# A change to a kernel

A Trainium2 kernel in raw Bass. Each change is traced through the code before it is run; then its result is given, and at the end why.

## The inputs

From the reference program:

~~~python
D_MODEL = 1024
BATCH = 1
SEQ = 256
DEPTH = 2
N_MEM = 256
HEAD_DIM = 64
EPS = 1e-6
MASK_VALUE = -1e9
LB_FLOOR = 1e-30
FOX_W = D_MODEL // 4
FOX_H = FOX_W // HEAD_DIM
FOX_BLOCK = 128
HG_W = D_MODEL // 4
HG_H = HG_W // HEAD_DIM
HG_K = HEAD_DIM
HG_V = HEAD_DIM
HG_CHUNK = 64
M2_W = D_MODEL // 2
M2_P = HEAD_DIM
M2_H = M2_W // M2_P
M2_G = 2
M2_N = 128
M2_CONV = 4
M2_CHUNK = 128
M2_CONV_CH = M2_W + 2 * M2_G * M2_N
D_MIX = FOX_W + HG_W + M2_W
IN_SPLITS = (FOX_W, FOX_W, FOX_W, FOX_H, HG_W, HG_W, HG_W, HG_W, M2_W, M2_CONV_CH, M2_H)
D_IN = 3 * FOX_W + FOX_H + 4 * HG_W + M2_W + M2_CONV_CH + M2_H
XA_H = 4
XA_D = D_MODEL // XA_H
D_FF = 128 * ((8 * D_MODEL // 3 + 127) // 128)
N_EXPERTS = 8
TOP_K = 2
MOE_BLOCK = 128
N_DENSE = (DEPTH + 1) // 2
N_MOE = DEPTH // 2
kernel_name = 'hybrid_fox_hgrn2_ssd_moe_trunk'
~~~

The reference program's inputs, by name, type and shape:

~~~text
x: float32 [1, 256, 1024]
mem: float32 [1, 256, 1024]
mix_norm_w: float32 [2, 1024]
w_in: float32 [2, 1024, 3340]
fox_f_bias: float32 [2, 4]
fox_norm_w: float32 [2, 256]
hg_lb_raw: float32 [2, 256]
hg_norm_w: float32 [2, 256]
m2_conv_w: float32 [2, 4, 1024]
m2_conv_b: float32 [2, 1024]
m2_dt_bias: float32 [2, 8]
m2_a_log: float32 [2, 8]
m2_d: float32 [2, 8]
m2_norm_w: float32 [2, 512]
w_out: float32 [2, 1024, 1024]
xa_norm_w: float32 [2, 1024]
xa_mem_norm_w: float32 [2, 1024]
xa_w_q: float32 [2, 1024, 1024]
xa_w_kv: float32 [2, 1024, 2048]
xa_w_o: float32 [2, 1024, 1024]
ffn_norm_w: float32 [2, 1024]
ffn_w1: float32 [1, 1024, 5632]
ffn_w2: float32 [1, 2816, 1024]
moe_router: float32 [1, 1024, 8]
moe_w1: float32 [1, 8, 1024, 5632]
moe_w2: float32 [1, 8, 2816, 1024]
final_norm_w: float32 [1024]
~~~

## The kernel

This version passes the check below. Parts that the changes do not touch are left out, as marked.

~~~python
from contextlib import ExitStack
import numpy as np
import concourse.bass as bass
from concourse import mybir
ALU = mybir.AluOpType
ACT = mybir.ActivationFunctionType
F32 = mybir.dt.float32
F32R = mybir.dt.float32r
U32 = mybir.dt.uint32
AX = mybir.AxisListType
P = 128
D = 1024
S = 256
NT = S // P
KT = D // P
# ... lines 16 to 18 left out
NE = 8
DH = 64
# ... lines 21 to 58 left out
for _name, _w in (("lb_raw", 4), ("router", KT * NE), ("final_w", D)):
# ... lines 60 to 83 left out
    for half in LEVELS:
# ... lines 85 to 87 left out
def build(nc, x, mem, par, con, lvl, lin_w, ffn_w, out):
    groups = []
    for layer in range(DEPTH):
# ... lines 91 to 98 left out
    def chunk0(layer, name=None):
# ... lines 100 to 104 left out
    def width(n):
        gate = [layer * (LIN_CHUNKS + FFN_CHUNKS) + CIDX["gate_small", c] for layer in range(DEPTH) for c in range(2)]
        return KT // 2 * GATES if n in gate else CW
    with ExitStack() as ctx:
# ... lines 109 to 123 left out
        xTh, xTl = sb("xTh", [P, KT, S], F32R), sb("xTl", [P, KT, S], F32R)
        mTh, mTl = sb("mTh", [P, KT * S], F32R), sb("mTl", [P, KT * S], F32R)
        memTh, memTl = (m.rearrange("p (k s) -> p k s", k=KT) for m in (mTh, mTl))
        xgh, xgl = (m.rearrange("p (k e s) -> p k e s", e=2, k=KT) for m in (mTh, mTl))
        kvX_at = -(-nc.sbuf_base // 32) * 32
        kvX = sb("kvX", [P, 4 * D])
        kX = kvX[:, 0:2 * D].rearrange("p (k s) -> p k s", k=KT)
# ... lines 131 to 151 left out
        def par_(name, layer=None):
# ... lines 153 to 188 left out
        qX = carve(0, KT, S)
# ... lines 190 to 206 left out
        router_parts = over("router_parts", 17440, KT * 2 * NE).rearrange("p (k a e) -> p k a e", a=2, e=NE)
# ... lines 208 to 239 left out
        pb = ctx.enter_context(nc.psum_tensor("pb", [P, 8, 512], F32))[:]
# ... lines 241 to 253 left out
        xT_hi = sem("xT_hi")
        xT_lo = sem("xT_lo")
# ... lines 256 to 356 left out
        def turn_no(layer, what):
            i = ("mix", "mem", "mixed", "xa", "ffn").index(what)
            return 24 * layer + 4 * i + (4 if layer and i else 0)
        def rows_no(layer, what):
            i = ("mix", "mem", "heads", "m2", "xa", "ffn").index(what)
            return 6 * layer + i + (1 if layer and i else 0)
        def turn_bank(no, b):
            return 4 + (b ^ 2 if no in (turn_no(0, "mixed"), turn_no(1, "mixed")) else b)
        def tile_bank(what, t, b):
            return 4 + b if t == 0 else b if what == "ffn" else 2 + b
        def bank(name, layer):
            return 2 * (GI[name, layer] % 2)
        block = ctx.enter_context(nc.Block())
        @block.sync
        def _(sp):
# ... lines 372 to 374 left out
            columns = PCOL["router"][0]
            sp.dma_start(params[:, 0:columns], par[:, 0:columns]).then_inc(first_in, 16)
            def load(n, src):
                if n >= RING:
                    sp.wait_ge(w_used, n - RING + 1)
                sp.dma_start(raw[:, n % RING, 0:width(n)], src[:, 0:width(n)]).then_inc(slot_loaded[n % RING], 16)
# ... lines 381 to 410 left out
        def _(pool):
            pool.wait_ge(first_in, 32)
            roots = [0]
            def root(cols):
                pool.wait_ge(ss_ready, roots[0] + 1)
                roots[0] += 1
                ss, rs = (v.rearrange("p (t c) -> p t c", c=10)[:, :, cols] for v in (ssq, rstd))
                n = NT * (cols.stop - cols.start)
# ... lines 419 to 456 left out
            for layer in range(DEPTH):
# ... lines 458 to 466 left out
                root(slice(0, 8))
                root(slice(8, 10))
# ... lines 469 to 473 left out
        def _(act):
            split, squares = [0], [0]
            def split_to(n):
                while split[0] <= min(n, MOE0 - 1):
# ... lines 478 to 481 left out
                    c = slice(0, width(m))
# ... lines 483 to 492 left out
            def square_tile(t, c=slice(0, D)):
# ... lines 494 to 502 left out
            def turn_out(no, dst, w, parts=range(4)):
                for b in parts:
# ... lines 505 to 509 left out
                    ins.then_inc(xT_hi, 1)
            def turn_out_tile(layer, what, w, t, parts=range(4)):
                for b in parts:
                    act.wait_ge(turned, turn_no(layer, what) + 4 * t + b + 1)
                    for i in range(2):
                        k = 2 * b + i
                        ins = nc.scalar.activation(xTh[:, k, t * P:(t + 1) * P],
                                                   pb[:, tile_bank(what, t, b), i * P:(i + 1) * P], ACT.Copy,
                                                   scale=w[:, k:k + 1])
                    ins.then_inc(xT_hi, 1)
            def take(name, layer, *ops):
                after(name, layer)
                projected(act, name, layer)
                b = bank(name, layer)
# ... lines 524 to 531 left out
            def cols(ap):
# ... lines 533 to 535 left out
            for layer in range(DEPTH):
                mix_w, gate0 = par_("mix_w", layer), chunk0(layer, PROJ[0][0])
                if layer == 0:
# ... lines 539 to 542 left out
                    turn_out(turn_no(layer, "mix"), xTh, mix_w, range(2))
                    split_to(gate0 + 1)
                    turn_out(turn_no(layer, "mix"), xTh, mix_w, range(2, 4))
                    act.dma_start(memrows, mem.rearrange("b (t p) d -> p (b t) d", p=P)).then_inc(mem_in, 16)
                else:
                    square_tile(0)
                    split_to(gate0 + 1)
                    turn_out_tile(layer, "mix", mix_w, 0, range(2))
                    square_tile(1)
                    turn_out_tile(layer, "mix", mix_w, 0, range(2, 4))
# ... lines 553 to 555 left out
                    turn_out_tile(layer, "mix", mix_w, 1)
# ... lines 557 to 559 left out
                if layer == 0:
                    act.wait_ge(tables_in, 32)
                    nc.scalar.activation(router_parts[:, :, 0, :], par_("router").rearrange("p (k e) -> p k e", e=NE),
# ... lines 563 to 565 left out
                take("hq_hf", layer, (cols(hqT), 0, 512, ACT.Silu, 1.0, 0), (cols(hfT), 0, 512, ACT.Copy, 1.0, 1))
                act.wait_ge(xn_ready, rows_no(layer, "mem") + 1)
                for dst, odd, at in ((Qf, 0, 64), (Qf, 1, 0), (Kf, 0, 96), (Kf, 1, 32)):
                    rows = slice(at, at + 32)
# ... lines 570 to 577 left out
                nc.scalar.activation(hr, cols(hfT), ACT.Exp, scale=-1.0).then_inc(hg_e, 1)
                after("fq_fk", layer)
                projected(act, "fq_fk", layer)
                for one, dst, scale in ((0, Qf, DH ** -0.5), (1, Kf, 1.0)):
                    src = pb[:, bank("fq_fk", layer) + one, :].rearrange("p (a s) -> p a s", a=FOX_H // 2)
                    for odd in range(2):
                        r = slice(DH * odd, DH * odd + DH)
                        ins = nc.scalar.activation(dst[r, odd:FOX_H:2, :], src[r], ACT.Copy, scale=scale)
                ins.then_inc(lin_act, 1)
                turn_out(turn_no(layer, "mem"), memTh, par_("mem_w", layer))
# ... lines 588 to 590 left out
                for dst, odd, at in ((Kf, 1, 0), (Qf, 1, 32), (Kf, 0, 64), (Qf, 0, 96)):
                    rows = slice(at, at + 32)
# ... lines 593 to 610 left out
                def take_xbc(i):
                    after(f"xbc{i}", layer)
                    projected(act, f"xbc{i}", layer)
                    for b in range(2):
                        ins = nc.scalar.activation(
                            xraw[:, 4 * i + 2 * b:4 * i + 2 * b + 2, 3:],
                            pb[:, bank(f"xbc{i}", layer) + b, :].rearrange("p (a s) -> p a s", a=2), ACT.Copy)
# ... lines 618 to 653 left out
                b = bank("z", layer)
# ... lines 655 to 668 left out
                turn_out(turn_no(layer, "mixed"), xTh, par_("out_w", layer), range(2))
                take("xv0", layer, (vX[:, :, 0:512], 0, 512, ACT.Copy, 1.0, None))
                turn_out(turn_no(layer, "mixed"), xTh, par_("out_w", layer), range(2, 4))
# ... lines 672 to 675 left out
                turn_out(turn_no(layer, "xa"), xTh, par_("xa_w", layer))
                take("xv1", layer, (vX[:, :, 512:1024], 0, 512, ACT.Copy, 1.0, None))
                def queries(i, c):
                    act.wait_ge(w_used, last_chunk(layer, f"xq{i}") + c)
                    k = 4 * i + 2 * c
                    nc.scalar.activation(qX[:, k:k + 2, :].rearrange("p a s -> p (a s)"),
                                         pb[:, bank(f"xq{i}", layer) + c, :], ACT.Copy,
# ... lines 683 to 694 left out
                def outputs_hi(i):
                    act.wait_ge(xa_o, 4 * layer + 2 * i + 2)
                    nc.scalar.activation(xTh[:, 4 * i:4 * i + 4, :].rearrange("p (b a) s -> p b (a s)", a=2),
# ... lines 698 to 722 left out
                for t in range(NT):
                    turn_out_tile(layer, "ffn", par_("ffn_w", layer), t)
# ... lines 725 to 735 left out
            for t in range(NT):
                if t:
                    act.wait_ge(xn_ready, rows_no(1, "ffn") + 1)
# ... lines 739 to 745 left out
            def experts(p):
# ... lines 747 to 781 left out
                            nc.scalar.activation(xsilu[:, j % 2, :], pb[:, j % 2, 0:S], ACT.Silu).then_inc(silu_ready, 1)
                            if j >= 1:
                                hidden_hi(act, j - 1, expert)
                            if j == 1 and e == 1:
                                selections_turned(pair + p * (NE // 2))
                        split_experts(W1_CHUNKS + 1 + HRING)
                        hidden_hi(act, NF // 2 - 1, expert)
                        if e == 1 and not last:
                            gathered_hi(pair + (p * (NE // 2) + 1), 0)
                            split_experts(W1_CHUNKS + 5 + HRING)
                            gathered_hi(pair + (p * (NE // 2) + 1), 1)
                        split_experts(FFN_CHUNKS - 1 + HRING)
                for phase in range(2):
                    gathered_hi(p * (NE // 2), phase, 6 - 2 * phase)
                act.wait_ge(routed_ok, 1)
                with act.Fori(0, NE // 2 - 1) as pair:
                    two_experts(pair, False)
                two_experts(NE // 2 - 1, True)
                if p == 0:
                    more = act.value_load(over_flag[0:1, :].bitcast(U32), min_val=0, max_val=1)
                act.wait_ge(last_half, p + 1)
                nc.scalar.activation(yh[:, 0:512], pb[:, 2, :], ACT.Copy).then_inc(last_hi, 1)
                act.wait_ge(w_used, (p + 1) * NE * FFN_CHUNKS + MOE0)
                nc.scalar.activation(yh[:, 512:D], pb[:, 3, :], ACT.Copy).then_inc(last_hi, 1)
                for half in range(2):
                    c = slice(half * 512, (half + 1) * 512)
                    for t in range(NT):
                        act.wait_ge(last_added, 4 * p + 2 * half + t + 1)
                        i = 2 * half + t
                        ins = nc.scalar.activation(xn[:, t, c], h[:, t, c], ACT.Square, scale=D ** -0.5,
                                                   accum_out=ssq[:, i:i + 1])
                ins.then_inc(sq_act, 1)
                return more if p == 0 else None
            def hidden_hi(eng, j, expert):
                eng.wait_ge(hid_turned, expert * (NF // 2) + (j + 1))
                nc.scalar.activation(xhTh[:, 2 * j:2 * j + 2, :],
                                     pb[:, 4 + j % 2, 0:2 * P].rearrange("p (f s) -> p f s", f=2),
                                     ACT.Copy).then_inc(hT_hi, 1)
            more = experts(0)
            with act.If(more):
                for c in range(HRING):
                    first_chunk(1, c)
                experts(1)
            act.wait_ge(fin_weighted, 1)
            act.wait_ge(rs_ready, 8 * DEPTH)
            nc.scalar.activation(xn[:, 1, :], xn[:, 1, :], ACT.Copy, scale=rstd[:, 1:2]).then_inc(fin_act, 1)
        @block.tensor
        def _(pe):
            ident = const("ident")
            upto, after, before, ones = const("upto"), const("after"), const("before"), const("ones")
            ones_after = consts[:, CCOL["ones"][0]:CCOL["ones"][0] + 2 * P]
            upto_ones = consts[:, CCOL["upto"][0]:CCOL["upto"][0] + 2 * P]
            pe.wait_ge(first_in, 32)
            for i in range(5):
                nc.tensor.matmul(pb[:, 2, 0:P], ident, ident, start=True, stop=True)
            def turn(no, rows, parts=range(4)):
                pe.wait_ge(xn_ready, rows + 1)
                for b in parts:
                    for i in range(2):
                        k = 2 * b + i
                        for t in range(NT):
                            mm = nc.tensor.transpose(pb[:, turn_bank(no, b), i * S + t * P:i * S + (t + 1) * P],
                                                     xn[:, t, k * P:(k + 1) * P], ident)
                    mm.then_inc(turned, 1)
            def turn_tile(layer, what, t):
                for b in range(4):
                    if what == "mix" and t and b >= 2:
                        pe.wait_ge(xT_lo, turn_no(layer, what) + b - 1)
                    for i in range(2):
                        k = 2 * b + i
                        mm = nc.tensor.matmul(pb[:, tile_bank(what, t, b), i * P:(i + 1) * P],
                                              h[:, t, k * P:(k + 1) * P], xn[:, t, 0:P], start=True, stop=True)
                    mm.then_inc(turned, 1)
            def split_product(o, lhs, rhs, first, last):
                (lh, ll), (rh, rl) = lhs, rhs
                nc.tensor.matmul(o, lh, rh, start=first, stop=False)
                nc.tensor.matmul(o, lh, rl, start=False, stop=False)
                return nc.tensor.matmul(o, ll, rh, start=False, stop=last)
            def parts(n):
                return whi[:, n % HRING, 0:width(n)], wlo[:, n % RING, 0:width(n)]
# ... lines 862 to 878 stand in the diff
            def project(name, layer, act_in, chunks=(0, 1), norm=None):
                g = GI[name, layer]
                prev = groups[g - 2]
                if 0 in chunks and g >= 2 and prev[0] != "w1":
                    pe.wait_ge(lin_dve if by_dve(prev) else lin_act, evac_count(prev))
                b = bank(name, layer)
                for c in chunks:
                    n = layer * (LIN_CHUNKS + FFN_CHUNKS) + CIDX[name, c]
                    pe.wait_ge(lo_ready, n + 1)
# ... lines 888 to 906 stand in the diff
                    mm.then_inc(w_used, 1)
            X, M = (xTh, xTl), (memTh, memTl)
            for layer in range(DEPTH):
                if layer == 0:
                    turn(turn_no(layer, "mix"), rows_no(layer, "mix"))
                    project("gate_small", layer, X, norm="mix")
                else:
                    pe.wait_ge(xn_ready, rows_no(layer, "mix") + 1)
                    turn_tile(layer, "mix", 0)
                    rows_product("gate_small", layer, X, 0, 0, norm="mix")
                    rows_product("gate_small", layer, X, 1, 0, norm="mix")
                    pe.wait_ge(xn_ready, rows_no(layer, "mix") + 2)
                    turn_tile(layer, "mix", 1)
                    rows_product("gate_small", layer, X, 0, 1, norm="mix")
                    rows_product("gate_small", layer, X, 1, 1, norm="mix")
                project("hq_hf", layer, X)
                project("fq_fk", layer, X)
                pe.wait_ge(tables_in, 32)
                turn(turn_no(layer, "mem"), rows_no(layer, "mem"))
                project("fv_hi", layer, X, (0,))
                pe.wait_ge(fox_w, layer + 1)
                pe.wait_ge(xT_lo, turn_no(layer, "mem") + 1)
                for a in range(FOX_H // 2):
                    o = pb[:, 4, a * S:(a + 1) * S]
                    nc.tensor.matmul(o[:, 0:P], Wf[:, 0, a, :], upto, start=True, stop=True)
                    nc.tensor.matmul(o[:, P:S], Wf[:, 0, a, :], ones, start=True, stop=False)
                    mm = nc.tensor.matmul(o[:, P:S], Wf[:, 1, a, :], upto, start=False, stop=True)
                mm.then_inc(fox_c, 1)
                project("fv_hi", layer, X, (1,))
                pe.wait_ge(lin_act, evac_count(("fq_fk", layer)))
                pe.wait_ge(fox_unit, layer + 1)
                pe.wait_ge(fox_rows, layer + 1)
                pe.wait_ge(xT_lo, turn_no(layer, "mem") + 4)
                for hd in range(FOX_H):
                    b = pb[:, 4 + hd, 0:3 * P]
                    nc.tensor.matmul(b[:, 0:P], Qf[:, hd, 0:P], Kf[:, hd, 0:P], start=True, stop=False)
                    nc.tensor.matmul(b[:, 0:P], ident, const("neg"), start=False, stop=True)
                    nc.tensor.matmul(b[:, P:3 * P], Qf[:, hd, P:S], Kf[:, hd, :], start=True, stop=False)
                    mm = nc.tensor.matmul(b[:, 2 * P:3 * P], ident, const("neg"), start=False, stop=True)
                mm.then_inc(fox_lg, 1)
                project("xbc0", layer, X, (0,))
                pe.wait_ge(fox_p, layer + 1)
                for hd in range(FOX_H):
                    for i in range(3):
                        n = 3 * hd + i
                        mm = nc.tensor.transpose(pb[:, 4 + n // 4, (n % 4) * P:(n % 4 + 1) * P],
                                                 Pf[:, hd, i * P:(i + 1) * P], ident)
                mm.then_inc(fox_pt, 1)
                pe.wait_ge(m2_w, layer + 1)
                for rnd in range(2):
                    o = pb[:, 7, rnd * S:(rnd + 1) * S]
                    nc.tensor.matmul(o[:, 0:P], Wm[:, 0, rnd, :], const("after"), start=True, stop=True)
                    mm = nc.tensor.matmul(o[:, P:S], Wm[:, 1, rnd, :], upto, start=True, stop=True)
                mm.then_inc(m2_c, 1)
                pe.wait_ge(lin_act, evac_count(("fv_hi", layer)))
                project("xbc0", layer, X, (1,))
                project("xbc1", layer, X, (0,))
                pe.wait_ge(m2_rows, layer + 1)
                pe.wait_ge(fox_ptc, layer + 1)
                for hd in range(FOX_H):
                    v = vtok[:, :, hd * DH:(hd + 1) * DH]
                    o = pb[:, 7, :].rearrange("p (t h d) -> p t h d", t=NT, h=FOX_H)
                    nc.tensor.matmul(o[:, 0, hd, :], PTf[:, hd, 0, :], v[:, 0, :], start=True, stop=True)
                    nc.tensor.matmul(o[:, 1, hd, :], PTf[:, hd, 1, :], v[:, 0, :], start=True, stop=False)
                    mm = nc.tensor.matmul(o[:, 1, hd, :], PTf[:, hd, 2, :], v[:, 1, :], start=False, stop=True)
                mm.then_inc(fox_o, 1)
                project("xbc1", layer, X, (1,))
                pe.wait_ge(fox_ok, layer + 1)
                for lv in range(NL):
                    n = layer * NL + lv
                    pe.wait_ge(hg_qk, n + 1)
                    if lv - 2 in WIDE:
                        pe.wait_ge(hg_wide, layer * len(WIDE) + lv - 2 - MASKED + 1)
                    elif lv >= 2:
                        pe.wait_ge(hg_sel, layer * (MASKED + 1) + lv - 1)
                    Q = (hqT.rearrange("p a s -> p (a s)") if lv == 0 else Ql[:, lv % 2, :])
                    K = (hk if lv == 0 else Kl[:, lv % 2, :])
                    b = 4 + 2 * (lv % 2)
                    for hd in range(HG_H):
                        r = slice(DH * (hd % 2), DH * (hd % 2) + DH)
# ... lines 987 to 998 left out
                    if lv in (1, 3):
                        project("z", layer, X, ((lv - 1) // 2,))
                project("xk0", layer, M, (0,))
                def segments(rnd):
                    for i in range(4):
                        r = slice(32 * i, 32 * i + 32)
                        nc.tensor.matmul(pb[:, 4 + i, 0:2 * P], Km[r, rnd, 0:P], Qm[r, rnd, :], start=True, stop=True)
                    for i in range(4):
                        r = slice(32 * i, 32 * i + 32)
# ... lines 1008 to 1014 left out
                for hd in range(HG_H):
                    v = vtok[:, :, 256 + hd * DH:256 + (hd + 1) * DH]
                    at = 4 * (hd % 2) + 2 * (hd // 2)
                    o = pb[:, bank("z", layer) + 1, :].rearrange("p (t h d) -> p t h d", t=NT, h=HG_H)
# ... lines 1019 to 1036 left out
                segments(1)
                pe.wait_ge(hg_ok, layer + 1)
                project("xk1", layer, M, (1,))
                pe.wait_ge(m2_m, 2 * layer + 2)
                for hd in range(M2_H):
                    xh, m = xcd[:, :, hd * DH:(hd + 1) * DH], Mm[hd // 4][:, hd % 4, :]
                    o = slice(hd * DH, (hd + 1) * DH)
                    nc.tensor.matmul(pb[:, 4, o], m[:, 0:P], xh[:, 0, :], start=True, stop=True)
                    nc.tensor.matmul(pb[:, 5, o], m[:, P:2 * P], xh[:, 0, :], start=True, stop=False)
                    mm = nc.tensor.matmul(pb[:, 5, o], m[:, 2 * P:3 * P], xh[:, 1, :], start=False, stop=True)
                mm.then_inc(m2_y, 1)
                turn(turn_no(layer, "mixed"), rows_no(layer, "heads"), range(2))
                project("xv0", layer, M)
                project("out0", layer, X, (0,), norm="mixed")
                turn(turn_no(layer, "mixed"), rows_no(layer, "m2"), range(2, 4))
                project("out1", layer, X, (0,))
                project("out0", layer, X, (1,), norm="mixed")
                project("out1", layer, X, (1,))
                project("xv1", layer, M)
                turn(turn_no(layer, "xa"), rows_no(layer, "xa"))
                project("xq0", layer, X, norm="xa")
                project("xq1", layer, X, (0,))
                def attend(hd):
                    if hd % 2:
                        pe.wait_ge(lin_act, evac_count((f"xq{hd // 2}", layer)))
                    else:
                        pe.wait_ge(q_half, 2 * layer + hd // 2 + 1)
                    for t in range(NT):
                        for k in range(2):
                            mm = nc.tensor.matmul(pb[:, 4 + hd, t * S:(t + 1) * S],
                                                  qX[:, 2 * hd + k, t * P:(t + 1) * P], kX[:, 2 * hd + k, :],
                                                  start=(k == 0), stop=(k == 1))
                    mm.then_inc(xa_lg, 1)
                def turn_weights(hd):
                    pe.wait_ge(xa_pn, 4 * layer + hd + 1)
                    for m in range(2):
                        for t in range(NT):
                            mm = nc.tensor.transpose(pb[:, 4 + hd, m * S + t * P:m * S + (t + 1) * P],
                                                     Px[:, 2 * hd + t, m * P:(m + 1) * P], ident)
                    mm.then_inc(xa_pt, 1)
                def weigh_values(hd):
                    pe.wait_ge((xa_pta, xa_ptd)[hd // 2], 2 * layer + hd % 2 + 1)
                    for k in range(2):
                        for m in range(2):
                            c = hd * 256 + k * P
                            mm = nc.tensor.matmul(pb[:, 4 + hd, k * S:(k + 1) * S], vX[:, m, c:c + P],
                                                  PTx[:, hd, m, :], start=(m == 0), stop=(m == 1))
                    mm.then_inc(xa_o, 1)
                attend(0)
                attend(1)
                project("xq1", layer, X, (1,))
                attend(2)
                turn_weights(0)
                turn_weights(1)
                attend(3)
                weigh_values(0)
                turn_weights(2)
                weigh_values(1)
                turn_weights(3)
                weigh_values(2)
                weigh_values(3)
                pe.wait_ge(xa_ol, 2 * layer + 1)
                project("xo0", layer, X, (0,))
                project("xo1", layer, X, (0,))
                pe.wait_ge(xa_ol, 2 * layer + 2)
                rows_product("xo0", layer, X, 1, 0)
                rows_product("xo1", layer, X, 1, 0).then_inc(tile0_done, 1)
                rows_product("xo0", layer, X, 1, 1)
                rows_product("xo1", layer, X, 1, 1)
                pe.wait_ge(xn_act, layer + 1)
                turn_tile(layer, "ffn", 0)
                pe.wait_ge(xn_ready, rows_no(layer, "ffn") + 1)
                turn_tile(layer, "ffn", 1)
                if layer == 0:
                    for j in range(NF // 2):
                        if j >= 2:
                            pe.wait_ge(g_ready, j - 1)
                        b = 4 + 2 * (j % 2)
                        for i in range(2):
                            n = chunk0(0) + 2 * j + i
# ... lines 1117 to 1125 stand in the diff
                            mm.then_inc(w_used, 1)
                    def second_product(c, t):
                        n = chunk0(0) + W1_CHUNKS + c
                        if t == 0:
                            pe.wait_ge(hT_lo, c + 1)
                            pe.wait_ge(lo_ready, n + 1)
                        w = [part.rearrange("p (k m) -> p k m", k=2) for part in parts(n)]
                        for k in range(2):
                            f = 2 * c + k
                            for half in range(2):
                                mm = split_product(pb[:, 2 * t + half, :],
                                                   [part[:, f, t * P:(t + 1) * P] for part in (hTh, hTl)],
                                                   [part[:, k, half * 512:(half + 1) * 512] for part in w],
                                                   f == 0, f == NF - 1)
                        if t == NT - 1:
                            mm.then_inc(w_used, 1)
                        return mm
                    for c in range(W2_CHUNKS - 2):
                        second_product(c, 0)
                        second_product(c, 1)
                    second_product(W2_CHUNKS - 2, 0)
                    second_product(W2_CHUNKS - 1, 0).then_inc(tile0_done, 1)
                    second_product(W2_CHUNKS - 2, 1)
                    second_product(W2_CHUNKS - 1, 1)
            def keep_going(n):
# ... lines 1151 to 1161 stand in the diff
                mm = nc.tensor.matmul(pb[:, 4, t * NE:(t + 1) * NE], lgT[0:2 * NE, t * P:(t + 1) * P],
                                      const("pair")[0:2 * NE, :], start=True, stop=True)
            mm.then_inc(rt_lg, 1)
            keep_going(8)
            pe.wait_ge(rank_tables, 1)
            pe.wait_ge(rt_sum, 1)
            nc.tensor.matmul(pb[:, 2, 0:NE], rank_before, routed_r[:, 0, :], start=True, stop=True)
            nc.tensor.matmul(pb[:, 2, NE:2 * NE], rank_ones, routed_r[:, 0, :], start=True, stop=False)
            nc.tensor.matmul(pb[:, 2, NE:2 * NE], rank_before, routed_r[:, 1, :], start=False,
                             stop=True).then_inc(rt_rank, 1)
            nc.tensor.matmul(pb[:, 3, 0:NE], rank_ones, routed_r[:, 0, :], start=True, stop=False)
            nc.tensor.matmul(pb[:, 3, 0:NE], rank_ones, routed_r[:, 1, :], start=False,
                             stop=True).then_inc(rt_rank, 1)
            def experts(p):
                def gather(pair, phase, b=6):
                    if phase == 0:
                        pe.wait_ge(sel_ready, pair + 1)
                    elif b == 6:
                        pe.wait_ge(xg_lo, pair * 4 + 2)
                    for k in range(4 * phase, 4 * phase + 4):
                        o = pb[:, b + k // 2 % 2, (k % 2) * S:(k % 2 + 1) * S]
                        for t in range(NT):
                            for i, part in enumerate((xnh, xnl)):
                                mm = nc.tensor.matmul(o, part[:, t, k * P:(k + 1) * P],
                                                      sel[:, t, :, :].rearrange("p e s -> p (e s)"),
                                                      start=(t + i == 0), stop=(t + i == NT))
                        if k % 2:
                            mm.then_inc(gathered, 1)
                def turn_selections():
                    for e in range(2):
                        for t in range(NT):
                            mm = nc.tensor.transpose(pb[:, 6, (2 * e + t) * P:(2 * e + t + 1) * P],
                                                     sel[:, t, e, :].bitcast(F32), ident)
                    mm.then_inc(selT_psum, 1)
                def spread_outputs(count, t, e):
                    if t == 0:
                        pe.wait_ge(y_lo, count + 1)
                    else:
                        pe.wait_ge(ffn_added, count * 2 + 1)
                    for half in range(2):
                        c = slice(half * 512, (half + 1) * 512)
                        nc.tensor.matmul(pb[:, 6 + half, :], selT[:, e, t * P:(t + 1) * P], yh[:, c], start=True, stop=False)
                        mm = nc.tensor.matmul(pb[:, 6 + half, :], selT[:, e, t * P:(t + 1) * P], yl[:, c],
                                              start=False, stop=True)
                    mm.then_inc(spread, 1)
                def two_experts(pair, last):
                    for e in range(2):
                        expert = pair * 2 + (e + p * NE)
                        lag = pair * 2 + (e + p * NE)
                        def turn_hidden(j):
                            pe.wait_ge(g_ready, expert * (NF // 2) + (NF // 2 + j + 1))
                            for i in range(2):
                                mm = nc.tensor.transpose(pb[:, 4 + j % 2, i * P:(i + 1) * P],
                                                         xgated[:, j % 2, i * P:(i + 1) * P], ident)
                            mm.then_inc(hid_turned, 1)
                        def ready(c):
                            pe.wait_ge(lo_ready, expert * FFN_CHUNKS + (MOE0 + c + 1))
                            n = MOE0 + e * FFN_CHUNKS + c
                            return whi[:, n % HRING, :], xlo_slots[(n - MOE0) % XRING]
                        for j in range(NF // 2):
                            pe.wait_ge(g_ready, expert * (NF // 2) + (NF // 2 + max(0, j - 1)))
                            for c in range(2):
                                if j == 0 and e == 0:
                                    pe.wait_ge(xg_lo, pair * 4 + (p * 2 * NE + 2 * c + 2))
                                w = [part.rearrange("p (k m) -> p k m", k=KT // 2) for part in ready(2 * j + c)]
                                for kk in range(KT // 2):
                                    k = c * (KT // 2) + kk
                                    mm = split_product(pb[:, j % 2, :], [part[:, k, e, :] for part in (xgh, xgl)],
                                                       [part[:, kk, :] for part in w], k == 0, k == KT - 1)
                                mm.then_inc(w_used, 1)
                            if j >= 1:
                                if j >= 3:
                                    pe.wait_ge(hT_lo, expert * (NF // 2) + (NF // 2 + j - 2))
                                turn_hidden(j - 1)
                            if j == 1 and e == 1:
                                pe.wait_ge(ffn_added, lag * 2)
                                turn_selections()
                            if j == 3:
                                if e == 1:
                                    pe.wait_ge(selT_ready, pair + (p * (NE // 2) + 1))
# ... lines 1242 to 1244 left out
                        def second_product(c, halves):
                            w = [part.rearrange("p (k m) -> p k m", k=2) for part in ready(W1_CHUNKS + c)]
                            pe.wait_ge(hT_lo, expert * (NF // 2) + (NF // 2 + c + 1))
                            for k in range(2):
                                f = 2 * c + k
                                for half in halves:
                                    mm = split_product(pb[:, 2 + half, :], [part[:, f, :] for part in (xhTh, xhTl)],
                                                       [part[:, k, half * 512:(half + 1) * 512] for part in w],
# ... lines 1253 to 1268 left out
                        if last and e == 1:
                            def spread_half(half):
                                pe.wait_ge(last_lo, 2 * p + half + 1)
                                c = slice(half * 512, (half + 1) * 512)
# ... lines 1273 to 1303 left out
        def _(dve):
# ... lines 1305 to 1310 left out
            def split_to(n):
                while split[0] <= min(n, MOE0 - 1):
                    m = split[0]
                    dve.wait_ge(hi_ready, m + 1)
                    c = slice(0, width(m))
# ... lines 1316 to 1336 left out
            def turn_out(no, hi, lo, w, parts=range(4)):
                for b in parts:
                    dve.wait_ge(xT_hi, no + b + 1)
# ... lines 1340 to 1345 left out
            def turn_out_tile(layer, what, w, t, parts=range(4)):
                for b in parts:
                    dve.wait_ge(xT_hi, turn_no(layer, what) + 4 * t + b + 1)
                    for i in range(2):
                        k = 2 * b + i
                        c = slice(t * P, (t + 1) * P)
                        ins = V.scalar_tensor_tensor(out=xTl[:, k, c],
                                                     in0=pb[:, tile_bank(what, t, b), i * P:(i + 1) * P],
                                                     scalar=w[:, k:k + 1], in1=xTh[:, k, c].bitcast(F32),
# ... lines 1355 to 1371 left out
            def add_rows(name, layer, half):
                projected(dve, name, layer)
                b = bank(name, layer)
# ... lines 1375 to 1390 left out
            for layer in range(DEPTH):
                mix_w, gate0 = par_("mix_w", layer), chunk0(layer, PROJ[0][0])
                if layer == 0:
                    split_to(gate0)
                    turn_out(turn_no(layer, "mix"), xTh, xTl, mix_w, range(2))
                    split_to(gate0 + 1)
                    turn_out(turn_no(layer, "mix"), xTh, xTl, mix_w, range(2, 4))
# ... lines 1398 to 1409 left out
                else:
                    turn_out_tile(layer, "mix", mix_w, 0, range(2))
# ... lines 1412 to 1414 left out
                    turn_out_tile(layer, "mix", mix_w, 0, range(2, 4))
                    scaled_unit(1)
                    turn_out_tile(layer, "mix", mix_w, 1)
# ... lines 1418 to 1420 left out
                if layer == 0:
                    dve.wait_ge(tables_in, 32)
                    dve.wait_ge(router_split, 1)
                    V.tensor_tensor(router_parts[:, :, 1, :], par_("router").rearrange("p (k e) -> p k e", e=NE),
                                    router_parts[:, :, 0, :].bitcast(F32), ALU.subtract).then_inc(router_split, 1)
# ... lines 1426 to 1478 left out
                turn_out(turn_no(layer, "mem"), memTh, memTl, par_("mem_w", layer))
# ... lines 1480 to 1483 left out
                for a in range(2):
                    i = 2 * layer + a
                    c = slice(a * S, (a + 1) * S)
# ... lines 1487 to 1498 left out
                V.tensor_reduce(nmax[:, 0:4], pb[:, 4:8, 0:P], AX.X, ALU.max, negate=True)
                V.tensor_reduce(nmax[:, 4:8], pb[:, 4:8, P:3 * P], AX.X, ALU.max, negate=True).then_inc(fox_max, 1)
# ... lines 1501 to 1529 left out
                def operands(lv):
# ... lines 1531 to 1534 left out
                    def part(ap, x):
                        return ap.rearrange("p (b x i) -> p b x i", x=2, i=half)[:, :, x, :]
                    e = El[:, (lv - 1) % 2, :]
                    V.tensor_tensor(part(Ql[:, lv % 2, :], 1), part(hq, 1), part(e, 1), ALU.mult)
                    V.tensor_tensor(part(Kl[:, lv % 2, :], 0), part(hk, 0), part(e, 0), ALU.mult).then_inc(hg_qk, 1)
# ... lines 1540 to 1569 left out
                V.tensor_copy(xn[:, :, 256:512], pb[:, bank("z", layer) + 1, :].rearrange("p (t c) -> p t c", t=NT)
# ... lines 1571 to 1577 left out
                link(V.tensor_reduce(ss[:, :, 0:8], sqh.rearrange("p t (h d) -> p t h d", d=DH), AX.X, ALU.add))
# ... lines 1579 to 1612 left out
                link(V.tensor_reduce(ss[:, :, 8:10], sqh.rearrange("p t (h d) -> p t h d", d=256), AX.X, ALU.add))
                V.tensor_scalar(ss[:, :, 8:10], ss[:, :, 8:10], 1.0 / 256, EPS, ALU.mult, ALU.add).then_inc(ss_ready, 1)
                turn_out(turn_no(layer, "mixed"), xTh, xTl, par_("out_w", layer), range(2))
# ... lines 1616 to 1622 left out
                turn_out(turn_no(layer, "mixed"), xTh, xTl, par_("out_w", layer), range(2, 4))
# ... lines 1624 to 1631 left out
                turn_out(turn_no(layer, "xa"), xTh, xTl, par_("xa_w", layer))
                after("xv1", layer)
                def softmax_max(hd):
                    dve.wait_ge(xa_lg, 4 * layer + hd + 1)
                    V.tensor_reduce(nmax[:, 2 * hd:2 * hd + 2],
                                    pb[:, 4 + hd, :].rearrange("p (t m) -> p t m", t=NT), AX.X,
                                    ALU.max, negate=True).then_inc(xa_max, 1)
                def softmax_scale(hd):
                    c = slice(2 * hd, 2 * hd + 2)
# ... lines 1641 to 1646 left out
                def outputs_lo(i):
                    dve.wait_ge(xa_oh, 2 * layer + i + 1)
                    V.tensor_tensor(xTl[:, 4 * i:4 * i + 4, :].rearrange("p (b a) s -> p b (a s)", a=2),
                                    pb[:, 4 + 2 * i:6 + 2 * i, :],
                                    xTh[:, 4 * i:4 * i + 4, :].rearrange("p (b a) s -> p b (a s)", a=2).bitcast(F32),
# ... lines 1652 to 1674 left out
                def add_tile(t, half):
                    hh = h[:, t, half * 512:(half + 1) * 512]
                    return V.tensor_tensor(hh, hh, pb[:, bank(f"xo{half}", layer) + t, :], ALU.add)
# ... lines 1678 to 1683 left out
                square_tile1(slice(0, 512), 2)
# ... lines 1685 to 1690 left out
                square_tile1(slice(512, D), 3)
                V.scalar_tensor_tensor(out=ssq[:, 1:2], in0=ssq[:, 2:3], scalar=EPS, in1=ssq[:, 3:4], op0=ALU.add,
                                       op1=ALU.add).then_inc(ss_ready, 1)
                turn_out_tile(layer, "ffn", par_("ffn_w", layer), 0, range(1))
                scaled_unit(1)
                for b in range(4):
                    turn_out_tile(layer, "ffn", par_("ffn_w", layer), 1, (b,))
                    if b < 3:
                        turn_out_tile(layer, "ffn", par_("ffn_w", layer), 0, (b + 1,))
# ... lines 1700 to 1769 left out
            link(V.tensor_reduce(most, pb[:, 3, 0:NE], AX.X, ALU.max))
# ... lines 1771 to 1782 left out
            def experts(p):
# ... lines 1784 to 1847 left out
                for half in range(2):
                    c = slice(half * 512, (half + 1) * 512)
# ... lines 1850 to 1872 left out
def kernel(**inputs):
# ... lines 1874 to 1887 left out
    par += [columns(a["hg_lb_raw"].reshape(-1)),
            a["moe_router"][0].reshape(KT, P, NE).transpose(1, 0, 2).reshape(P, KT * NE), rows(a["final_norm_w"])]
    par = np.ascontiguousarray(np.concatenate(par, axis=1))
    def projection(w, form):
        w = w.reshape(KT, P, -1)
# ... lines 1893 to 1897 left out
    for l in range(DEPTH):
# ... lines 1899 to 1904 left out
        for i in range(2):
            s = slice(512 * i, 512 * i + 512)
# ... lines 1907 to 1911 left out
    def swiglu(w1, w2, expert):
        if expert:
            w1 = w1.reshape(2, KT // 2, P, 2, NF // 2, S).transpose(4, 0, 2, 1, 3, 5).reshape(NF, P, CW)
        else:
            w1 = w1.reshape(KT, P, 2, NF, P).transpose(3, 1, 0, 2, 4).reshape(NF, P, CW)
        w2 = w2.reshape(NF // 2, 2, P, D).transpose(0, 2, 1, 3).reshape(NF // 2, P, CW)
        return np.concatenate([w1, w2])
    ffn = np.stack([swiglu(a["ffn_w1"][0], a["ffn_w2"][0], False)] +
                   [swiglu(a["moe_w1"][0, e], a["moe_w2"][0, e], True) for e in range(NE)])
    arrays = {"x": a["x"], "mem": a["mem"], "par": par, "con": constants(), "lvl": level_masks(), "lin_w": lin,
              "ffn_w": ffn}
# ... lines 1923 to 1933 left out
~~~

## The check

Each version is built for the chip and then run in the instruction-level simulator with its race detector on. The run must end, and the outputs must be finite and agree with the reference within bounds. A version can fail by a data race, a semaphore race, a deadlock, NaN or inf, wrong values, a read of memory that it has not written, or a refusal by the build. The simulator fills memory that was never written with NaN and refuses most reads of bytes that still belong to an earlier tile.

## Change 1, to the kernel above

~~~diff
--- before.py
+++ after.py
@@ -862,17 +862,47 @@
             def columns_ready(layer, what, k, t=0):
                 count = 2 * (k // 2) + 2 if what == "ffn" else 4 * t + k // 2 + 1
                 pe.wait_ge(xT_lo, turn_no(layer, what) + count)
+            def high_columns_ready(layer, what, k, t=0):
+                pe.wait_ge(xT_hi, turn_no(layer, what) + 4 * t + k // 2 + 1)
+            def rows_by_halves(o, act_in, w, c, t, layer, norm):
+                token = slice(t * P, (t + 1) * P)
+                tile = t if norm == "mix" and layer else 0
+                (xh, xl), (wh, wl) = act_in, w
+                for kk in range(KT // 2):
+                    k = c * (KT // 2) + kk
+                    high_columns_ready(layer, norm, k, tile)
+                    nc.tensor.matmul(o, xh[:, k, token], wh[:, kk, :], start=(k == 0), stop=False)
+                    nc.tensor.matmul(o, xh[:, k, token], wl[:, kk, :], start=False, stop=False)
+                for kk in range(KT // 2):
+                    k = c * (KT // 2) + kk
+                    columns_ready(layer, norm, k, tile)
+                    mm = nc.tensor.matmul(o, xl[:, k, token], wh[:, kk, :], start=False, stop=(k == KT - 1))
+                return mm
+            def columns_by_halves(o, act_in, w, i, layer, norm):
+                cols = slice(i * P, (i + 1) * P)
+                tile = 1 if norm == "ffn" else 0
+                (xh, xl), (wh, wl) = act_in, w
+                for k in range(KT):
+                    high_columns_ready(layer, norm, k, tile)
+                    nc.tensor.matmul(o, wh[:, k, cols], xh[:, k, :], start=(k == 0), stop=False)
+                    nc.tensor.matmul(o, wl[:, k, cols], xh[:, k, :], start=False, stop=False)
+                for k in range(KT):
+                    columns_ready(layer, norm, k, tile)
+                    mm = nc.tensor.matmul(o, wh[:, k, cols], xl[:, k, :], start=False, stop=(k == KT - 1))
+                return mm
             def rows_product(name, layer, act_in, c, t, norm=None):
                 n = layer * (LIN_CHUNKS + FFN_CHUNKS) + CIDX[name, c]
                 if t == 0:
                     pe.wait_ge(lo_ready, n + 1)
                 w = [part.rearrange("p (k m) -> p k m", k=KT // 2) for part in parts(n)]
-                for kk in range(KT // 2):
-                    k = c * (KT // 2) + kk
-                    if norm:
-                        columns_ready(layer, norm, k, t)
-                    mm = split_product(pb[:, bank(name, layer) + t, 0:width(n) // (KT // 2)], [part[:, k, t * P:(t + 1) * P] for part in act_in],
-                                       [part[:, kk, :] for part in w], k == 0, k == KT - 1)
+                o = pb[:, bank(name, layer) + t, 0:width(n) // (KT // 2)]
+                if norm:
+                    mm = rows_by_halves(o, act_in, w, c, t, layer, norm)
+                else:
+                    for kk in range(KT // 2):
+                        k = c * (KT // 2) + kk
+                        mm = split_product(o, [part[:, k, t * P:(t + 1) * P] for part in act_in],
+                                           [part[:, kk, :] for part in w], k == 0, k == KT - 1)
                 if t == NT - 1:
                     mm.then_inc(w_used, 1)
                 return mm
@@ -888,19 +918,21 @@
                     if PROJ[PIDX[name]][1] == "T":
                         w = [part.rearrange("p (k m) -> p k m", k=KT) for part in parts(n)]
                         for i in range(2):
+                            if norm and c == 0 and i == 0:
+                                mm = columns_by_halves(pb[:, b, 0:S], act_in, w, 0, layer, norm)
+                                continue
                             for k in range(KT):
-                                if norm and c == 0 and i == 0:
-                                    columns_ready(layer, norm, k)
                                 mm = split_product(pb[:, b + c, i * S:(i + 1) * S],
                                                    [part[:, k, i * P:(i + 1) * P] for part in w],
                                                    [part[:, k, :] for part in act_in], k == 0, k == KT - 1)
                     else:
                         w = [part.rearrange("p (k m) -> p k m", k=KT // 2) for part in parts(n)]
                         for t in range(NT):
+                            if norm and t == 0:
+                                rows_by_halves(pb[:, b, 0:width(n) // (KT // 2)], act_in, w, c, 0, layer, norm)
+                                continue
                             for kk in range(KT // 2):
                                 k = c * (KT // 2) + kk
-                                if norm and t == 0:
-                                    columns_ready(layer, norm, k)
                                 mm = split_product(pb[:, b + t, 0:width(n) // (KT // 2)],
                                                    [part[:, k, t * P:(t + 1) * P] for part in act_in],
                                                    [part[:, kk, :] for part in w], k == 0, k == KT - 1)
@@ -1117,9 +1149,10 @@
                             pe.wait_ge(lo_ready, n + 1)
                             w = [part.rearrange("p (k m) -> p k m", k=KT) for part in parts(n)]
                             for half in range(2):
+                                if j + i + half == 0:
+                                    columns_by_halves(pb[:, b, 0:S], X, w, 0, 0, "ffn")
+                                    continue
                                 for k in range(KT):
-                                    if j + i + half == 0:
-                                        columns_ready(0, "ffn", k, 1)
                                     mm = split_product(pb[:, b + i, half * S:(half + 1) * S],
                                                        [part[:, k, half * P:(half + 1) * P] for part in w],
                                                        [part[:, k, :] for part in X], k == 0, k == KT - 1)
@@ -1151,11 +1184,13 @@
                 for i in range(n):
                     nc.tensor.matmul(pb[:, 5, 0:P], ident, ident, start=True, stop=True)
             pe.wait_ge(router_split, 2)
+            router = [router_parts[:, k, :, :].rearrange("p a e -> p (a e)") for k in range(KT)]
+            for k in range(KT):
+                high_columns_ready(1, "ffn", k, 1)
+                nc.tensor.matmul(pb[0:2 * NE, 0, 0:S], router[k], xTh[:, k, :], start=(k == 0), stop=False)
             for k in range(KT):
                 columns_ready(1, "ffn", k, 1)
-                w = router_parts[:, k, :, :].rearrange("p a e -> p (a e)")
-                nc.tensor.matmul(pb[0:2 * NE, 0, 0:S], w, xTh[:, k, :], start=(k == 0), stop=False)
-                mm = nc.tensor.matmul(pb[0:2 * NE, 0, 0:S], w, xTl[:, k, :], start=False, stop=(k == KT - 1))
+                mm = nc.tensor.matmul(pb[0:2 * NE, 0, 0:S], router[k], xTl[:, k, :], start=False, stop=(k == KT - 1))
             mm.then_inc(rt_cols, 1)
             pe.wait_ge(rt_copied, 1)
             for t in range(NT):
~~~

### Trace

1. The hunks, in order.
 - Hunk 1a: new `high_columns_ready`, a PE wait on `xT_hi` at `turn_no + 4 * t + k // 2 + 1`.
 - Hunk 1b: new `rows_by_halves` and `columns_by_halves`. These issue all the products that read `xTh` behind `xT_hi`, then the products that read `xTl` behind `xT_lo`. Output `o` is in PSUM.
 - Hunk 1c: `rows_product` uses `rows_by_halves` when `norm` is set (gate_small of layer 1, banks `bank` and `bank + 1`).
 - Hunk 2: `project` uses the halves for the first product of gate_small (layer 0), out0 and xq0, in banks 0 to 3.
 - Hunk 3: the first dense FFN product, into `pb[:, 4, 0:S]`.
 - Hunk 4: the router product, into `pb[0:16, 0, 0:S]`, 8 high products and then 8 low.

2. Counts of `xT_hi`. `turn_no` for layer 0 gives mix 0, mem 4, mixed 8, xa 12, ffn 16. For layer 1 it gives mix 24, mem 32, mixed 36, xa 40, ffn 44. ACT increments once per `b`, in `turn_out` and in `turn_out_tile`. For ffn it runs `for t in range(NT): turn_out_tile(layer, "ffn", ..., t)`, so tile 0 takes 17 to 20 and tile 1 takes 21 to 24 in layer 0. With `tile = 1`, k = 0 waits for 21, k = 4 for 23 and k = 7 for 24. Each covers all of tile 0 and the needed `b` of tile 1. In layer 1 the values are 49, 51 and 52. The bytes of `xTh` are therefore written before the high products read them.

3. Counts of `xT_lo`. DVE runs ffn as t0 b0, t1 b0, t0 b1, t1 b1, and so on. `columns_ready` asks for `2 * (k // 2) + 2`, which is 2, 4, 6, 8. It ignores `t` there, so the low products read written bytes. For mix in layer 1 the tile number is `t`, as before; otherwise, ffn apart, it is 0.

4. Accumulation flags. In `rows_by_halves` with c = 0, k runs 0 to 3: start only at the first high product, no stop. With c = 1, k runs 4 to 7: no start, stop at the last low product. `columns_by_halves` starts at k = 0 and stops at the last low product of k = 7. The three terms per k are the same three as in `split_product`, reordered. The Trainium skill says a matmul without the first flag adds where its bits are set, so the sums agree up to rounding.

5. Could a new PE wait hang? Each former wait on `xT_lo` sat behind the same `xT_hi` increments, because DVE itself waits `xT_hi` before each `b`. Every new wait is met no later than one of the old ones. The only increments of `xT_hi` in the printed lines are on ACT. No hang follows, and no second incrementer is seen.

6. The earlier start changes which accesses the output bank may meet. The old first product came after DVE had read the turned block. Now it comes after ACT has, while DVE may still read it. The question for each place is whether `o` shares a bank with a block DVE still needs.

7. Hunk 2. `turn_bank` is 4 plus 0 to 3, so turned blocks lie in banks 4 to 7. The outputs lie in `2 * (GI % 2)` plus 0 or 1, so 0 to 3. They are disjoint, and the wait on the previous group's evacuation is kept in `project`. For xq0, `c == 0` and `i == 0` make `pb[:, b, 0:S]` the old destination. In the row form `mm` is set by t = 1 after the `continue`. Nothing fails here.

8. Hunk 1c, layer 1 mix. Tile 0 uses banks 4 to 7 and tile 1 uses `2 + b`, banks 2 to 5. The output is `bank("gate_small", 1) + t`. If that bank were 2, the t = 1 product would go to bank 3, which holds the tile 1 block b = 1. The old code began that product with only b = 0 known to be consumed, so it would already have destroyed block 1. As the kernel before passes, the bank is 0, and outputs in banks 0 and 1 meet no turned block.

9. Hunk 3, dense FFN of layer 0. The output is bank 4, and `tile_bank("ffn", 0, 0)` is also 4. Could DVE still be reading t0 b0 from bank 4 when `xT_hi` reaches 21? DVE runs `turn_out_tile(layer, "ffn", ..., 0, range(1))` and only then `scaled_unit(1)`. PE waits `pe.wait_ge(xn_ready, rows_no(layer, "ffn") + 1)` before `turn_tile(layer, "ffn", 1)`, which reads the `xn[:, 1, 0:P]` that the name and place of `scaled_unit(1)` indicate it writes. Its body is left out. On that reading DVE's bank 4 read precedes the increment in the strict FIFO the skill gives for VectorE, and PE's turn of tile 1 and its bank 4 write follow. Tile 1 itself sits in banks 0 to 3 and does not meet this output. Bank 5 is first written after every `xT_lo` wait of the product, so its t0 b1 block has been read.

10. Hunk 4, the router. The output is `pb[0:2 * NE, 0, 0:S]`: bank 0, partitions 0 to 15, columns 0 to 255. `tile_bank("ffn", 1, 0)` returns `b`, hence bank 0 too, and its two blocks occupy columns 0 to 255. So the turned block t1 b0 lies exactly under the output.
 The first router matmul (k = 0, `start=True`) waits `xT_hi >= 44 + 4 + 0 + 1 = 49`. DVE's reader `turn_out_tile(layer, "ffn", ..., 1, (b,))` with b = 0 waits `dve.wait_ge(xT_hi, turn_no(layer, what) + 4 * t + b + 1)`, also 49, and then reads `in0=pb[:, tile_bank(what, t, b), i * P:(i + 1) * P]`. The same increment releases both the writer and the reader.

11. Does another wait order them, as in step 9? The `scaled_unit(1)` chain covers only t0 b0, because DVE reads t1 b0 after it. Between layer 1's `turn_tile(layer, "ffn", 1)` and the router, PE has only the definition of `keep_going` and `pe.wait_ge(router_split, 2)`. `router_split` comes from the layer 0 section and was met long before. The `if layer == 0` body is skipped. The first wait that covers DVE's read is `columns_ready(1, "ffn", 0, 1)`, `xT_lo >= 46`, and it now stands after all eight high matmuls. Previously it stood before the first.

12. Consequence. PE writes bank 0 in partitions 0 to 15 while DVE reads the same bytes over all partitions, with no order. The Trainium skill states that a TensorE write with a VectorE read of one bank and quadrant at once is a collision that the hardware does not arbitrate. If PE wins, DVE subtracts `xTh` from router partials, so `xTl` would also be wrong. Blocks b = 1 to 3 of tile 1 lie in banks 1 to 3, which the router does not write.

13. Weighing. Counts, flags, waits and operands hold, and step 9 closes through `xn_ready`, with one unseen body. Step 10 is an unordered pair on every schedule, since both sides hang on `xT_hi` 49 and nothing later links them. A detector would report it before any output is compared. The forecast is a data race on PSUM bank 0 between the first router matmul and DVE's low part of tile 1, block 0.

Verdict before the run: it fails with a data race (chance of passing: 4 in 100).

### Result

The version failed with a data race.

~~~text
PsumBankConflict: PSUM bank conflict (core 0): PE WRITE(pb) and the earlier DVE READ(pb) both use PSUM bank 0, partitions 0-31, and nothing orders them: the earlier instruction is DVE instruction #562 and engine PE is only synchronized with DVE instructions through #560.
Prior Instruction I-16525 : DVE TensorScalarPtr out=[dt.float32r@xTl_set+384:[[2048, 128], [1, 128]]] in=[dt.float32@pb_set+128:[[4096, 128], [1, 128]], dt.float32@params_set+133:[[1308, 128], [1, 1]], dt.float32@xTh_set+384:[[2048, 128], [1, 128]]] op0=AluOpType.mult reverse0=False op1=AluOpType.subtract reverse1=False apply_transpose=False is_tensor_scalar_addr=False is_scalar_tensor_tensor=True is_tensor_tensor_scan=False negate_second_output=False  update:S[xT_lo]++1
Current Instruction I-8869 :  PE Matmult wait:S[xT_hi]>=49 out=[dt.float32@pb_set:[[4096, 16], [1, 256]]] in=[dt.float32r@xTh_set:[[2048, 128], [1, 256]], dt.float32r@router_parts_63_set:[[128, 128], [1, 16]]] start_tensor_calc=True stop_tensor_calc=False tile_size=(128, 32) tile_position=(0, 0) 
~~~

## Trying a fix

Steps 10 to 12 found it. DVE #562, raising `xT_lo`, is the second read of tile 1, block 0 (`pb_set+128`); PE's `xT_hi` 49 matmul overwrites bank 0 while synchronized through #560. The first router write needs `xT_lo` 46; step 9 covers the dense twin.

~~~diff
--- before.py
+++ after.py
@@ -1186,4 +1186,5 @@
             pe.wait_ge(router_split, 2)
             router = [router_parts[:, k, :, :].rearrange("p a e -> p (a e)") for k in range(KT)]
+            columns_ready(1, "ffn", 0, 1)
             for k in range(KT):
                 high_columns_ready(1, "ffn", k, 1)
~~~

The added call waits for `xT_lo` 44 + 2 = 46, which DVE raises with its second read of bank 0, so both reads precede the first router write. The other blocks of tile 1 lie in banks 1 to 3, and the high products still precede the remaining low waits. The old kernel had this wait at the same place, so a hang is unlikely. The remaining risk is a fault after the router that the stop hid. Chance of passing: 94 in 100.

The patched version passed the check.

The run confirms that the `xT_lo` 46 wait cures the fault. By the code it adds no more order than bank 0 needs, since DVE raises 46 with its last read of that block. The patched version was not run on a chip. Given up is one overlap: the first router product again waits for DVE's low part of block 0. The try's "step 9 covers the dense twin" leaned on the left-out body of `scaled_unit`; this run, with no wait added there, agrees. No run tested the other hunks alone.

## Why change 1 failed

A bank may be overwritten once its last reader is done, and DVE, not ACT, is the last reader of a turned block. `xT_hi` counts ACT's reads; `xT_lo` counts DVE's. Before the change `columns_ready(1, "ffn", k, 1)` stood in front of the first router write, so the wait for the operand also protected the bank.

The fault is real on a chip too: nothing keeps the two accesses apart, so they may meet in the collision that step 12 describes, or DVE may read bytes that PE has already overwritten.

The trace in hindsight. The forecast of a data race was right. Steps 10 and 11 decided it, and the message bears out the bank and the wait they named.

Two steps rested partly on inference. Step 8 argued the bank of gate_small in layer 1 from the old code passing, since the definition of `GI` is left out. Step 9 rested on the unseen body of `scaled_unit`. The failing run stopped in layer 1 without reporting the layer 0 product in bank 4, and the patched version passed with that product unchanged. Both runs agree with step 9, and the dense product needed no wait of its own to pass the check.

To carry over. When a PE wait is moved from the last reader's semaphore to an earlier engine's, check whether the matmul's output bank still holds a block that the last reader has yet to read, not only whether the matmul's inputs are ready.
